# A change to a kernel

A Trainium2 kernel in Tile. Each change is traced through the code before it is run; then its result is given, and at the end why.

## The inputs

From the reference program:

~~~python
D_MODEL = 1024
BATCH = 1
SEQ = 512
DEPTH = 2
CHUNK = 64
Q_BLOCK = 128
PLE_DIM = 256
RMS_EPS = 1e-6
SB_HEADS = 8
SB_HEAD_DIM = 64
SB_WIDTH = SB_HEADS * SB_HEAD_DIM
DA_HEADS = 4
DA_HEAD_DIM = 64
DA_V_DIM = 2 * DA_HEAD_DIM
DA_QK_WIDTH = DA_HEADS * 2 * DA_HEAD_DIM
DA_WIDTH = DA_HEADS * DA_V_DIM
ROPE_THETA = 500000.0
ROPE_DIM = DA_HEAD_DIM // 4
N_GROUPS = 4
EXPERTS_PER_GROUP = 8
N_EXPERTS = N_GROUPS * EXPERTS_PER_GROUP
TOP_K = 2
EXPERT_HIDDEN = 256
MOE_BLOCK = 256
IN_SIZES = (SB_WIDTH, SB_WIDTH, SB_WIDTH, DA_QK_WIDTH, DA_QK_WIDTH, DA_WIDTH, D_MODEL, D_MODEL)
IN_WIDTH = sum(IN_SIZES)
IN_OFFSETS = tuple(int(o) for o in np.cumsum(IN_SIZES)[:-1])
kernel_name = "hybrid_stickbreak_diffattn_hmoe_block"
_drawn_inputs = setup_inputs
def setup_inputs(seed: int = 0) -> dict:
    key = jax.random.key(seed)
    ks = jax.random.split(key, 26)
    D = D_MODEL
    def nrm(k, shape, scale):
        return jax.random.normal(k, shape, jnp.float32) * scale
    def gain(k, shape):
        return 1.0 + 0.02 * jax.random.normal(k, shape, jnp.float32)
    offset = jax.random.randint(ks[2], (BATCH, 1), 0, 4096, dtype=jnp.int32)
    positions = (offset + jnp.arange(SEQ, dtype=jnp.int32)[None, :]).astype(jnp.int32)
    return {
        "x": nrm(ks[0], (BATCH, SEQ, D), 1.0),
        "p": nrm(ks[1], (DEPTH, BATCH, SEQ, PLE_DIM), 1.0),
        "positions": positions,
        "g_mix": gain(ks[3], (DEPTH, D)),
        "w_in": nrm(ks[4], (DEPTH, D, IN_WIDTH), D ** -0.5),
        "lam_q1": nrm(ks[5], (DEPTH, DA_HEAD_DIM), 0.1),
        "lam_k1": nrm(ks[6], (DEPTH, DA_HEAD_DIM), 0.1),
        "lam_q2": nrm(ks[7], (DEPTH, DA_HEAD_DIM), 0.1),
        "lam_k2": nrm(ks[8], (DEPTH, DA_HEAD_DIM), 0.1),
        "g_subln": gain(ks[9], (DEPTH, DA_V_DIM)),
        "w_br_a": nrm(ks[10], (DEPTH, SB_WIDTH, D), SB_WIDTH ** -0.5),
        "w_br_b": nrm(ks[11], (DEPTH, DA_WIDTH, D), DA_WIDTH ** -0.5),
        "w_o": nrm(ks[12], (DEPTH, D, D), D ** -0.5),
        "g_ffn": gain(ks[13], (DEPTH, D)),
        "w_router_group": nrm(ks[14], (DEPTH, D, N_GROUPS), D ** -0.5),
        "b_router_group": nrm(ks[15], (DEPTH, N_GROUPS), 0.01),
        "w_router_expert": nrm(ks[16], (DEPTH, D, N_EXPERTS), D ** -0.5),
        "b_router_expert": nrm(ks[17], (DEPTH, N_EXPERTS), 0.01),
        "w_exp_gate": nrm(ks[18], (DEPTH, N_EXPERTS, D, EXPERT_HIDDEN), D ** -0.5),
        "w_exp_up": nrm(ks[19], (DEPTH, N_EXPERTS, D, EXPERT_HIDDEN), D ** -0.5),
        "w_exp_down": nrm(ks[20], (DEPTH, N_EXPERTS, EXPERT_HIDDEN, D), EXPERT_HIDDEN ** -0.5),
        "g_ple": gain(ks[21], (DEPTH, D)),
        "w_ple": nrm(ks[22], (DEPTH, PLE_DIM, D), PLE_DIM ** -0.5),
        "w_ple_gate": nrm(ks[23], (DEPTH, D, D), D ** -0.5),
        "g_final": gain(ks[24], (D,)),
    }
def setup_inputs(seed=0):
    import zlib
    import numpy as np
    out = dict(_drawn_inputs(seed))
    spreads = {}
    factors = {'b_router_group': 4.077, 'g_ple': 15.944, 'g_final': 8.113, 'b_router_expert': 2.849}
    for name, (base, spread) in spreads.items():
        noise = np.random.default_rng([zlib.crc32(name.encode()), seed]).standard_normal(out[name].shape)
        drawn = base * np.exp(spread * noise) if base else spread * noise
        out[name] = __import__('jax').numpy.asarray(drawn.astype(out[name].dtype))
    for name, factor in factors.items():
        out[name] = (out[name] * factor).astype(out[name].dtype)
    return out
~~~

## The kernel

This version passes the check below. Parts that the changes do not touch are left out, as marked.

~~~python
import math
from contextlib import ExitStack
import numpy as np
import concourse.bass as bass
import concourse.tile as tile
from concourse import mybir
from concourse.bass import ds
from concourse._compat import with_exitstack
F32 = mybir.dt.float32
F32R = mybir.dt.float32r
BF = mybir.dt.bfloat16
I32 = mybir.dt.int32
AF = mybir.ActivationFunctionType
OP = mybir.AluOpType
AX = mybir.AxisListType
PSUM = bass.MemoryType.PSUM
DRAM = bass.MemoryType.DRAM
L = 2
S = 512
D = 1024
NT = S // 128
KT = D // 128
EPS = 1e-6
NG = 4
# ... lines 25 to 46 stand in the diff
    return r
class Pair:
    def __init__(self, hi, lo):
        self.hi, self.lo = hi, lo
    def __getitem__(self, key):
        return Pair(self.hi[key], self.lo[key])
@with_exitstack
def trunk(ctx: ExitStack, tc: tile.TileContext, a, out):
    nc = tc.nc
    const = ctx.enter_context(tc.tile_pool(name="const", bufs=1))
    base = -(-nc.sbuf_base // 64) * 64
    nc.alloc_sbuf_tensor("arena", [128, 19 * 2048], F32, align_bytes=64)
    taken = [0]
    ps = ctx.enter_context(tc.tile_pool(name="ps", bufs=1, space=PSUM))
# ... lines 61 to 67 stand in the diff
        taken[0] += 1
        return nc.alloc_sbuf_tensor_at(f"{name}{taken[0]}", shape, dt, offset=base + int(i * 8192)).ap()
    def place(i):
# ... lines 71 to 73 left out
    def slot(i, shape, dt, name):
        if i == 20:
            return places[0].tile(shape, dt, name=name, tag="s20", bufs=1)
        return at(place(i), shape, dt, name)
    def p_proj():
        return ps.tile([128, 512], F32, name="proj", tag="proj", bufs=2)
    def p_z():
        return ps.tile([128, 512], F32, name="z", tag="z", bufs=4)
    def p_av():
        return ps.tile([128, 512], F32, name="av", tag="av", bufs=2)
    def mm3(o, lhs, rhs, start, stop, **kw):
        nc.tensor.matmul(o, lhs.hi, rhs.hi, start=start, stop=False, **kw)
        nc.tensor.matmul(o, lhs.hi, rhs.lo, start=False, stop=False, **kw)
        return nc.tensor.matmul(o, lhs.lo, rhs.hi, start=False, stop=stop, **kw)
# ... lines 88 to 90 left out
    def warm(n):
        p = p_z()
        for i in range(n):
            last = nc.tensor.matmul(p, onesb, onesb[:, None, :].to_broadcast([128, 4, 128]), start=True, stop=True)
        return last
    def f(ap):
        return ap.bitcast(F32)
    split_lo = [None]
    def split(src, dst, scale=None, eng=nc.vector):
        if scale is None:
            r = nc.scalar.activation(dst.hi, src, AF.Copy)
            split_lo[0] = eng.tensor_tensor(dst.lo, src, f(dst.hi), op=OP.subtract)
        else:
            r = nc.scalar.activation(dst.hi, src, AF.Copy, scale=scale)
            nc.vector.scalar_tensor_tensor(dst.lo, src, scale, f(dst.hi), op0=OP.mult, op1=OP.subtract)
        return r
    def sigmoid(dst, src):
        nc.scalar.activation(dst, src, AF.Abs)
        nc.scalar.activation(dst, dst, AF.Exp, scale=-1.0)
        nc.scalar.activation(dst, dst, AF.Ln, bias=1.0)
        nc.vector.scalar_tensor_tensor(dst, src, 0.0, dst, op0=OP.min, op1=OP.subtract)
        return nc.scalar.activation(dst, dst, AF.Exp)
    nc.scalar.preload_act_table_set("natural_log_exp_and_others")
    tmpc = ExitStack()
    temp = tmpc.enter_context(tc.tile_pool(name="temp", bufs=1, side="right"))
    ident = const.tile([128, 128], F32, name="ident")
    nc.vector.memset(ident, 0.0)
    nc.gpsimd.affine_select(ident, ident, pattern=[[1, 128]], compare_op=OP.not_equal, fill=1.0,
                            base=0, channel_multiplier=-1)
    identb = const.tile([128, 128], BF, name="identb")
    nc.vector.tensor_copy(identb, ident)
    scr = temp.tile([128, 128], F32, name="scr")
    nc.vector.memset(scr, -1.0)
    negones = const.tile([128, 128], F32R, name="negones")
    nc.vector.tensor_copy(negones, scr)
    scr2 = temp.tile([128, 128], F32, name="scr2")
    nc.gpsimd.affine_select(scr2, scr, pattern=[[-1, 128]], compare_op=OP.is_ge, fill=0.0,
                            base=0, channel_multiplier=1)
    negtri = const.tile([128, 128], F32R, name="negtri")
# ... lines 130 to 132 left out
    onesb = const.tile([128, 128], BF, name="onesb")
    nc.vector.memset(onesb, 1.0)
    later = temp.tile([128, 128], F32, name="later")
    nc.gpsimd.affine_select(later, ones, pattern=[[1, 128]], compare_op=OP.is_gt, fill=0.0,
# ... lines 137 to 149 stand in the diff
    nc.vector.memset(qrow, 0.0)
    nc.vector.memset(qrow[0:1, :64], 1.0)
    krow = const.tile([128, 128], BF, name="krow")
    nc.vector.memset(krow, 0.0)
    nc.vector.memset(krow[0:1, 64:], NEG)
    zrow = const.tile([1, NT * (NG + NE)], BF, name="zrow")
    nc.vector.memset(zrow, 0.0)
    mhalf = const.tile([128, 1], F32, name="mhalf")
    nc.vector.memset(mhalf, -0.5)
    epsc = const.tile([128, 1], F32, name="epsc")
    nc.vector.memset(epsc, EPS)
# ... lines 161 to 175 stand in the diff
    rb = const.tile([128, L, NG + NE], F32, name="rb")
    gb = const.tile([128, D], F32, name="gb")
    gcol = const.tile([128, 2, KT], F32, name="gcol")
    rs = const.tile([128, NT], F32, name="rs")
    cos = const.tile([128, NT, 8], F32, name="cos")
    sin = const.tile([128, NT, 8], F32, name="sin")
    def rotary(temp, after):
        posi = temp.tile([128, NT], I32, name="posi")
        nc.sync.dma_start(posi, a["pos"])
        with tc.issue_after(after.ins):
# ... lines 186 to 223 left out
        nc.vector.tensor_reduce(lsum, lprod, axis=AX.X, op=OP.add)
# ... lines 225 to 230 left out
    npool = ctx.enter_context(tc.tile_pool(name="norm", bufs=1))
    normed = [None]
    def norm(src, gain):
        pool = npool
        ss = pool.tile([128, 1], F32, name="ss", tag="ss", bufs=4)
        xs = pool.tile([128, D], F32, name="xs", tag="xs", bufs=2)
        nc.scalar.activation(xs, src, AF.Square, accum_out=ss)
# ... lines 238 to 249 left out
    class Halves:
        def __init__(self, s, name):
            self.t = [Pair(slot(s[h], [128, 4, 512], F32R, f"{name}h{h}"),
                           slot(s[2 + h], [128, 4, 512], F32R, f"{name}l{h}")) for h in range(2)]
# ... lines 254 to 259 left out
        def __init__(self, srcs, raws, his=(7, 8), pieces=1, first=(), eng=nc.vector, pool=(), depth=None, quick=()):
            self.pool, self.pooled = pool, None
            self.eng = eng
            self.first = first
            self.srcs, self.raw, self.low, self.done, self.i = srcs, {}, {}, {}, 0
            self.raws, self.his, self.pieces = raws, his, pieces
            self.depth = depth or len(raws)
            self.quick = quick
            self.nsplit = 0
        def load(self, i, eng=nc.sync, parts=1):
            if i < len(self.srcs) and i not in self.raw:
                src, shape = self.srcs[i][:2]
                s = self.raws[i % len(self.raws)]
                self.raw[i] = slot(s, list(shape), F32, "raw")
                self.low[i] = None if s == 20 else slot(s, list(shape), F32R, "wlo")
                for c in range(parts):
                    n = shape[1] // parts
                    self.loaded = eng.dma_start(self.raw[i][:, c * n:(c + 1) * n], src[:, c * n:(c + 1) * n])
                if len(self.srcs[i]) > 2 and self.srcs[i][2] is not None:
                    gain = self.srcs[i][2][:, :, None].to_broadcast(list(shape))
                    nc.gpsimd.tensor_tensor(self.raw[i], self.raw[i], gain, op=OP.mult)
# ... lines 281 to 285 left out
        def split(self, i, part=None, one=None):
# ... lines 287 to 332 left out
        def get(self, ahead=1):
            self.i += 1
            for j in range(ahead + 1):
                self.split(self.i - 1 + j)
            return self.done[self.i - 1]
        def ahead(self, less=0, split=False):
            if split:
                for j in range(len(self.his) - less):
                    self.split(self.i + j)
            for i in range(self.i, min(self.i + self.depth, len(self.srcs))):
                s = [self.raws[j % len(self.raws)] for j in range(i + 1)]
                if s[-1] in s[self.i - less:-1]:
                    break
                self.load(i)
    streams = [Stream([(a["win"][l, c], (128, KT, 256)) for c in range(20)]
                      + [(a["wo"][l, c], (128, KT, 256)) for c in range(4)], (5, 4, 9), pieces=2, first=(17, 15), eng=nc.gpsimd, quick=((8,0),(8,1),(9,0)))
               for l in range(L)]
    for l in range(L):
# ... lines 351 to 353 left out
        ws2 = Stream([(a["wple"][l], (128, 2, D))] + [(a["wpg"][l, c], std, gcol[:, 1]) for c in range(4)], (10, 6, 4, 9), pieces=4, first=(5,))
        if l == 0:
# ... lines 356 to 358 left out
            wk = first.enter_context(tc.tile_pool(name="first", bufs=1))
# ... lines 360 to 370 left out
        wk = work.enter_context(tc.tile_pool(name=f"att{l}", bufs=1))
# ... lines 372 to 395 left out
            def __init__(self, i, kl):
                u = slot(17 + i % 2, [128, 4, 512], F32R, "qk")
                self.q, self.k, self.kl = (u[:, 0], u[:, 1]), (u[:, 2], u[:, 3]), kl
# ... lines 399 to 565 left out
        for h in range(4):
            av = p_av()
            es = [da_scores(qk, 0), da_scores(qk, 1)]
# ... lines 569 to 594 left out
        wk = work.enter_context(tc.tile_pool(name=f"mrg{l}", bufs=1))
# ... lines 596 to 598 left out
        for dt in range(KT):
            w = ws1.get()
            sg = npool.tile([128, 2, 512], F32, name="sg", tag="xs", bufs=2)
            sg = [sg[:, 0], sg[:, 1]]
# ... lines 603 to 607 left out
            for j, (yT, nm) in enumerate(((yaT, "bra"), (ybT, "brb"))):
                raw = wk.tile([128, 4, 128], F32, name="brw", tag="brw", bufs=3)
# ... lines 610 to 613 left out
                p = p_av()
                mm(p, lambda k: br[:, k], lambda k: yT[:, k], 4)
                nc.vector.tensor_tensor(sg[j], sg[j], p, op=OP.mult)
            nc.vector.tensor_tensor(sg[0], sg[0], sg[1], op=OP.add)
            split(sg[0], mT[dt // 4][:, dt % 4])
        x = [slot(13 + h, [128, 2, D], F32, f"x{h}") for h in range(2)]
# ... lines 620 to 625 left out
        nc.vector.tensor_tensor(rw, rw, gcol[:, 0, :, None].to_broadcast([128, KT, NG + NE]), op=OP.mult)
        work.close()
        work = ctx.enter_context(ExitStack())
        keep = work.enter_context(tc.tile_pool(name=f"moe{l}", bufs=1))
# ... lines 630 to 649 stand in the diff
            eq = wk.tile(shape, F32, name=f"{nm}{t0}")
            nc.vector.tensor_tensor(eq, src, m[:, :, :, None].to_broadcast(shape), op=OP.is_equal)
            eqf = eq.rearrange("p t g e -> p (t g) e")
            io = iota32[:, None, :n].to_broadcast([128, shape[1] * groups, n])
            nc.vector.scalar_tensor_tensor(eqf, eqf, -99.0, io, op0=OP.mult, op1=OP.add)
            mi = wk.tile(shape[:3], F32, name=f"{nm}i{t0}")
            nc.vector.tensor_reduce(mi, eq, axis=AX.X, op=OP.min)
            nc.vector.tensor_tensor(oh, eq, mi[:, :, :, None].to_broadcast(shape), op=OP.is_equal)
        last_place = [None]
        def route(t0, t1):
            ts = slice(t0, t1)
            n = t1 - t0
            wide = [128, n, NG, EG]
            el = lg[:, ts, NG:].rearrange("p t (g e) -> p t g e", g=NG)
            oh = [wk.tile(wide, F32, name=f"oh{i}{t0}") for i in range(2)]
            first_max(el, top[:, 0, ts], oh[0], t0, t1, NG, EG, "ra")
            first_max(lg[:, ts, None, :NG], gmx[:, ts, None], goh[:, ts, None], t0, t1, 1, NG, "rg")
            e2 = wk.tile(wide, F32, name=f"rest{t0}")
            flat = "p t g e -> p t (g e)"
            nc.vector.scalar_tensor_tensor(e2.rearrange(flat), oh[0].rearrange(flat), NEG, lg[:, ts, NG:],
                                           op0=OP.mult, op1=OP.add)
            first_max(e2, top[:, 1, ts], oh[1], t0, t1, NG, EG, "rb")
# ... lines 672 to 695 stand in the diff
        ssq = wk.tile([128, NT, 3], F32, name="ssq")
        xs, spare = {}, None
        def part(t, i, cols=None):
            c0, n = cols or PARTS[i]
            xc = x[:, t][:, c0 * 256:(c0 + n) * 256]
            junk = wk.tile([128, 512], F32, name="junk", tag="junk", bufs=1)[:, :n * 256]
            nc.scalar.activation(junk, xc, AF.Square, accum_out=ssq[:, t, i:i + 1])
            first = 0 if spare else 1
            if i == first:
                xs[t] = (spare or npool).tile([128, D], F32, name="xs", tag="xs", bufs=4 if spare else 2)
            if i >= first:
                cs = slice(0 if i == first else c0 * 256, (c0 + n) * 256)
                nc.gpsimd.tensor_tensor(xs[t][:, cs], x[:, t][:, cs], gb[:, cs], op=OP.mult)
        def rstd(t):
            ss = wk.tile([128, 1], F32, name="ss", tag="ss", bufs=2)
            nc.vector.tensor_reduce(ss, ssq[:, t], axis=AX.X, op=OP.add)
# ... lines 712 to 715 left out
        def turned(t, i):
            c0, n = PARTS[i]
            pt = p_z()[:, :n * 256]
# ... lines 719 to 731 left out
        for half in range(2):
            ws = [ws1.get(), ws1.get(0)]
            for cc, t in PAIRED if half else [(c, t) for c in range(2) for t in range(NT)]:
# ... lines 735 to 743 left out
                if untold:
                    unsummed.append(turned(*untold.pop(0)))
                if c:
                    part(t, c - 1)
                if c < 3:
                    if c:
                        untold.append((t, c - 1))
# ... lines 751 to 753 left out
                while unsummed:
                    logits(*unsummed.pop(0))
                last_logits = logits(*turned(t, c - 1))
# ... lines 757 to 763 stand in the diff
                if t:
                    route(0 if t == 1 else t, t + 1)
        low.close()
        xgs = work.enter_context(tc.tile_pool(name=f"rows{l}", bufs=1, side="right"))
        places[0] = xgs
        ring = [gb] + [npool.tile([128, D], F32, name="ring", tag="xs", bufs=2) for i in range(2)]
        turns = [0]
# ... lines 771 to 798 stand in the diff
        nc.scalar.activation(gx, gx, AF.Exp)
        gp = wt("gp", [128, NT])
        nc.vector.tensor_reduce(gp, gx, axis=AX.X, op=OP.add)
        dm = wt("dm", [128, NT, NG])
        nc.vector.tensor_tensor(dm, top[:, 1], top[:, 0], op=OP.subtract)
        nc.vector.tensor_tensor(dm, dm, goh, op=OP.mult)
        m2 = wt("m2", [128, NT])
        nc.vector.tensor_reduce(m2, dm, axis=AX.X, op=OP.add)
        nc.scalar.activation(m2, m2, AF.Exp)
        m1 = wt("m1", [128, NT])
        nc.vector.tensor_scalar(m1, m2, 1.0, None, op0=OP.add)
        nc.vector.tensor_tensor(gp, gp, m1, op=OP.mult)
# ... lines 811 to 884 stand in the diff
                wa = wk.tile([128, 4, 512], F32, name="fwa")
# ... lines 886 to 892 stand in the diff
                nc.vector.tensor_scalar(cnt, cnt, 1.0, None, op0=OP.add)
                for t in range(NT):
                    tl = ring[1]
                    nc.sync.dma_start(tl, td[t * 128:(t + 1) * 128, :])
                    tT = ring[2].rearrange("p (k n) -> p k n", k=KT)
                    for h, p in transposed(tl):
                        nc.vector.tensor_copy(tT[:, 4 * h:4 * h + 4], p)
                    col = wk.tile([128, NE], F32, name="col")
                    nc.vector.tensor_tensor(col, ovg[:, t], oh, op=OP.mult)
                    cs = wk.tile([128, 1], F32, name="cs")
                    nc.vector.tensor_reduce(cs, col, axis=AX.X, op=OP.add)
# ... lines 904 to 910 stand in the diff
                        nc.tensor.transpose(pt[:, c * 128:(c + 1) * 128], sg[:, c * 128:(c + 1) * 128], ident)
                    nc.scalar.activation(hid, pt[:, :256].rearrange("p (c n) -> p c n", c=2), AF.Copy)
                    for h in range(2):
                        py = p_av()
                        for c in range(2):
                            nc.tensor.matmul(py, hid[:, c], wd[:, c, h * 512:(h + 1) * 512], start=c == 0, stop=c == 1)
                        xc = x[:, t][:, h * 512:(h + 1) * 512]
                        nc.vector.scalar_tensor_tensor(xc, py, cs, xc, op0=OP.mult, op1=OP.add)
# ... lines 919 to 1004 stand in the diff
        for t in range(NT):
            p = p_z()
            for k in range(2):
# ... lines 1008 to 1036 stand in the diff
            r = rs[:, t:t + 1]
            nc.scalar.activation(r, ss, AF.Ln, scale=1.0 / D, bias=epsc[:, 0:1])
            nc.scalar.activation(r, r, AF.Exp, scale=-0.5)
# ... lines 1040 to 1047 stand in the diff
        work = ctx.enter_context(ExitStack())
        wk = work.enter_context(tc.tile_pool(name=f"ple{l}", bufs=1))
        ssq = wk.tile([128, NT, 3], F32, name="ssq2")
        nc.vector.memset(ssq, 0.0)
        xs, spare = {}, wk
        for half in range(2):
            ws = [ws2.get(), ws2.get(0)]
            if half:
                if l + 1 < L:
                    odd[0] = not odd[0]
                    for i in range(2):
                        streams[l + 1].split(i)
                    odd[0] = not odd[0]
            banks = {}
            for cc, t in PAIRED:
# ... lines 1063 to 1079 left out
                    s = wk.tile([128, 512], F32, name="ps", tag="ps", bufs=3)[:, :n]
# ... lines 1081 to 1091 left out
                if c == 3:
                    r = rstd(t)
                    rows = slice(t * 128, (t + 1) * 128)
# ... lines 1095 to 1108 left out
class XTile:
    def __init__(self, halves):
        self.h = halves
# ... lines 1112 to 1114 left out
def _layout(i):
# ... lines 1116 to 1127 left out
    wgu = np.concatenate([wg, wu], 3).reshape(L, NE, 2, 4, 128, 2 * HID).transpose(0, 1, 2, 4, 3, 5)
    wdn = np.asarray(i["w_exp_down"]).reshape(L, NE, 2, 128, D).transpose(0, 1, 3, 2, 4)
# ... lines 1130 to 1168 left out
~~~

## The check

Each version is built for the chip and then run in the instruction-level simulator with its race detector on. The run must end, and the outputs must be finite and agree with the reference within bounds. A version can fail by a data race, a semaphore race, a deadlock, NaN or inf, wrong values, a read of memory that it has not written, or a refusal by the build. The simulator fills memory that was never written with NaN and refuses most reads of bytes that still belong to an earlier tile. Tile gives a tile its slot at its first write; tiles of one tag take their slots in the order in which the code first writes them, while other ready work may be reordered; a deadlock over slots is found when the kernel is built.

## Change 1, to the kernel above

~~~diff
--- before.py
+++ after.py
@@ -25,22 +25,22 @@
 EG = 8
 NE = NG * EG
 HID = 256
-CAP = 112
+CAP = 64
 NP = NE // 2
-BIG = 1024.0
+BIG = 2048.0
 NEG = -1e30
 INV_FREQ = [1.0, 0.1939227432012558, 0.03760603070259094, 0.007292664609849453,
             0.0014142135623842478, 0.00027424818836152554, 5.3182957344688475e-05,
             1.0313385246263351e-05]
 PAIRED = [(0, 0), (0, 1), (1, 0), (1, 1), (0, 2), (1, 2), (0, 3), (1, 3)]
 PARTS = [(0, 2), (2, 1), (3, 1)]
-EXPERT_SLOTS = [0, 1, 2, 3, 11, 12, 15, 16, 10, 6, 5, 4, 17, 20, 18, 9]
-def parted(i):
-    return i % 2 == 1 and i != 3
-def expert_slots():
+EXPERT_SLOTS = [0, 1, 2, 3, 15, 16, 11, 12, 10, 6, 17, 18, 5, 4, 9, 7, 8, 20]
+LAST_FREE = {10, 6, 4, 9, 5, 7, 8, 11, 12}
+SPILL_AT = 8
+def expert_slots(n):
     q, r = list(EXPERT_SLOTS), []
-    for k in range(3 * NE):
-        s = next(s for s in q if s != 20 or k % 3 == 1 and k >= 13 and not parted((k - 4) // 3))
+    for k in range(n):
+        s = next(s for s in q if k < n - 18 or s not in LAST_FREE)
         q.remove(s)
         q.append(s)
         r.append(s)
@@ -61,7 +61,7 @@
     dram = ctx.enter_context(tc.tile_pool(name="dram", bufs=1, space=DRAM))
     td = dram.tile([S, D], F32, name="td")
     xd = dram.tile([S, D], F32, name="xd")
-    ybuf = dram.tile([NP * CAP, D], F32, name="ybuf")
+    ybuf = dram.tile([2 * S, D], F32, name="ybuf")
     odd = [False]
     places = [None]
     def at(i, shape, dt, name):
@@ -137,13 +137,6 @@
                             base=0, channel_multiplier=-1)
     laterb = const.tile([128, 128], BF, name="laterb")
     nc.vector.tensor_copy(laterb, later)
-    nonesb = const.tile([128, 128], BF, name="nonesb")
-    nc.vector.memset(nonesb, -1.0)
-    nlaterb = const.tile([128, 128], BF, name="nlaterb")
-    nc.vector.tensor_scalar(nlaterb, later, -1.0, None, op0=OP.mult)
-    lastrow = const.tile([1, NE], BF, name="lastrow")
-    nc.vector.memset(lastrow, 0.0)
-    nc.vector.memset(lastrow[:, NP:], float(CAP - 1))
     maskb = const.tile([128, 128], BF, name="maskb")
     nc.vector.tensor_scalar(maskb, later, -1.0, -NEG, op0=OP.add, op1=OP.mult)
     qrow = const.tile([128, 128], BF, name="qrow")
@@ -161,15 +154,11 @@
     iota32 = const.tile([128, NE], F32, name="iota32")
     nc.gpsimd.iota(iota32, pattern=[[1, NE]], base=0, channel_multiplier=0,
                    allow_small_or_imprecise_dtypes=True)
-    iotac = const.tile([128, NP], F32, name="iotac")
-    nc.vector.tensor_scalar(iotac, iota32[:, :NP], float(CAP), None, op0=OP.mult)
-    rown = const.tile([128, 1], F32, name="rown")
-    nc.gpsimd.iota(rown, pattern=[[1, 1]], base=0, channel_multiplier=1, allow_small_or_imprecise_dtypes=True)
     iotarow = const.tile([128, CAP], F32, name="iotarow")
     nc.gpsimd.iota(iotarow, pattern=[[1, CAP]], base=0, channel_multiplier=0,
                    allow_small_or_imprecise_dtypes=True)
-    tokm = const.tile([128, NT], F32, name="tokm")
-    nc.gpsimd.iota(tokm, pattern=[[128, NT]], base=-int(BIG), channel_multiplier=1,
+    tokm = const.tile([128, 2, NT], F32, name="tokm")
+    nc.gpsimd.iota(tokm, pattern=[[S, 2], [128, NT]], base=-int(BIG), channel_multiplier=1,
                    allow_small_or_imprecise_dtypes=True)
     sub = const.tile([128, L], F32, name="sub")
     rw = const.tile([128, KT, NG + NE], F32, name="rw")
@@ -630,20 +619,20 @@
         routing = ctx.enter_context(ExitStack())
         wk = routing.enter_context(tc.tile_pool(name=f"route{l}", bufs=1))
         def wt(name, shape, dt=F32):
-            return (keep if name in ("idx", "slots", "gm2", "cint", "fo", "rt", "gate", "cnts", "own", "fop") else wk).tile(shape, dt, name=name)
+            return (keep if name in ("idx", "dst", "gm2", "cint", "fo", "rt", "gate", "cnts", "spl", "spi", "one64") else wk).tile(shape, dt, name=name)
         lg = wt("lg", [128, NT, NG + NE])
         gmx = wt("gmx", [128, NT])
         top = wt("top", [128, 2, NT, NG])
         goh = wt("goh", [128, NT, NG])
         fo = wt("fo", [128, 2, NT, NE], BF)
-        fop = wt("fop", [128, 2, NT, NP], BF)
-        tok = wt("tok", [128, 2, NT, NP], F32R)
+        fob = wt("fob", [128, NT, NE], BF)
+        tok = wt("tok", [128, 2, NT, NE])
         tmp = wt("tmp", [128, 2, NT, NE])
         rt = wt("rt", [128, 2, NT])
-        oc = wt("oc", [128, 2, NT, CAP], F32R)
+        oc = wt("oc", [128, 2, NT, CAP])
         pr = ps.tile([128, 512], F32, name="rank", tag="av", bufs=2)
         rk = pr[:, :(NT + 1) * NE].rearrange("p (t e) -> p t e", e=NE)
-        pi = ps.tile([128, 512], F32, name="places", tag="av", bufs=2)[:CAP, :NP]
+        pi = ps.tile([128, 512], F32, name="places", tag="av", bufs=2)[:, :NP]
         def first_max(src, m, oh, t0, t1, groups, n, nm):
             shape = [128, t1 - t0, groups, n]
             nc.vector.tensor_reduce(m, src, axis=AX.X, op=OP.max)
@@ -672,24 +661,24 @@
             gb4 = goh[:, ts, :, None].to_broadcast(wide)
             for i in range(2):
                 nc.vector.tensor_tensor(fo[:, i, ts].rearrange("p t (g e) -> p t g e", g=NG), oh[i], gb4, op=OP.mult)
+            nc.vector.tensor_tensor(fob[:, ts], fo[:, 0, ts], fo[:, 1, ts], op=OP.add)
             for t in range(t0, t1):
-                nc.tensor.matmul(rk[:, t], onesb[0:1], lastrow, start=True, stop=False, skip_group_check=True)
-                for tt, i in [(tt, i) for tt in range(t + 1) for i in range(2)]:
-                    for b, (one_, later_) in enumerate(((onesb, laterb), (nonesb, nlaterb))):
-                        es = slice(b * NP, (b + 1) * NP)
-                        nc.tensor.matmul(rk[:, t, es], later_ if tt == t else one_, fo[:, i, tt, es], start=False,
-                                         stop=b == 1 and tt == t and i == 1, skip_group_check=True)
-            nc.vector.tensor_tensor(fop[:, :, ts], fo[:, :, ts, :NP], fo[:, :, ts, NP:], op=OP.add)
-            nc.vector.tensor_tensor(tok[:, :, ts], fop[:, :, ts],
-                                    tokm[:, None, ts, None].to_broadcast([128, 2, n, NP]), op=OP.mult)
+                for tt in range(t + 1):
+                    nc.tensor.matmul(rk[:, t], laterb if tt == t else onesb, fob[:, tt], start=tt == 0, stop=tt == t,
+                                     skip_group_check=True)
+            nc.vector.tensor_tensor(tok[:, :, ts], fo[:, :, ts],
+                                    tokm[:, :, ts, None].to_broadcast([128, 2, n, NE]), op=OP.mult)
             nc.vector.tensor_tensor(tmp[:, :, ts], fo[:, :, ts], rk[:, None, ts].to_broadcast([128, 2, n, NE]), op=OP.mult)
             nc.vector.tensor_reduce(rt[:, :, ts], tmp[:, :, ts], axis=AX.X, op=OP.add)
             nc.vector.tensor_tensor(oc[:, :, ts], iotarow[:, None, None, :].to_broadcast([128, 2, n, CAP]),
                                     rt[:, :, ts, None].to_broadcast([128, 2, n, CAP]), op=OP.is_equal)
             for t in range(t0, t1):
                 for i in range(2):
-                    last_place[0] = nc.tensor.matmul(pi, oc[:, i, t], tok[:, i, t], start=i + t == 0,
-                                                     stop=i == 1 and t == NT - 1)
+                    for b in range(2):
+                        last_place[0] = nc.tensor.matmul(pi[b * CAP:(b + 1) * CAP], oc[:, i, t],
+                                                         tok[:, i, t, b * NP:(b + 1) * NP], start=i + t == 0,
+                                                         stop=i == 1 and t == NT - 1, tile_position=(0, b * CAP),
+                                                         skip_group_check=True)
         plog = p_z()[:, :NT * (NG + NE)]
         nc.tensor.matmul(plog, zrow[:, :128], zrow, start=True, stop=False, skip_group_check=True)
         plog = plog.rearrange("p (t e) -> p t e", t=NT)
@@ -757,7 +746,7 @@
                 r = rstd(t)
                 last_act = nc.scalar.activation(xs[t], xs[t], AF.Copy, scale=r)
                 nc.vector.scalar_tensor_tensor(lg[:, t], plog[:, t], r, rb[:, l], op0=OP.mult, op1=OP.add)
-                last_td = nc.sync.dma_start(td[t * 128:(t + 1) * 128, :], xs[t])
+                last_td = nc.scalar.dma_start(td[t * 128:(t + 1) * 128, :], xs[t])
                 if t == NT - 1:
                     with tc.issue_after(last_logits.ins):
                         warm(12)
@@ -771,28 +760,50 @@
         def row_place():
             turns[0] += 1
             return ring[(turns[0] - 1) % 4]
-        idx = wt("idx", [CAP, NP], I32)
-        nc.vector.tensor_scalar(idx, pi, BIG, 0.0, op0=OP.add, op1=OP.max)
+        def rows(dst, place, gone):
+            pf = keep.tile(list(place.shape), F32, name="pf")
+            nc.vector.tensor_scalar(pf, place, BIG, 0.0, op0=OP.add, op1=OP.max)
+            nc.vector.tensor_copy(dst, pf)
+            ge = keep.tile(list(place.shape), F32, name="ge")
+            nc.vector.tensor_scalar(ge, pf, float(S), -float(S), op0=OP.is_ge, op1=OP.mult)
+            nc.vector.tensor_tensor(gone, pf, ge, op=OP.add)
+        idx = wt("idx", [128, NP], I32)
+        dst = wt("dst", [128, NP], I32)
+        rows(dst, pi, idx)
         with tc.issue_after(last_place[0].ins):
             for t in range(NT):
-                for i in range(2):
-                    nc.tensor.matmul(rk[:, NT], onesb, fo[:, i, t], start=t + i == 0, stop=t + i == NT)
+                nc.tensor.matmul(rk[:, NT], onesb, fob[:, t], start=t == 0, stop=t == NT - 1)
         with tc.issue_after(last_place[0].ins):
             warm(16)
-        cnts = wt("cnts", [128, 2, NP])
-        nc.vector.tensor_copy(cnts, rk[:, NT].rearrange("p (b n) -> p b n", b=2))
-        both = wt("both", [128, NP])
-        nc.vector.tensor_tensor(both, cnts[:, 0], cnts[:, 1], op=OP.add)
-        cmax = wt("cmax", [128, 1])
-        nc.vector.tensor_reduce(cmax, both, axis=AX.X, op=OP.max)
+        cnts = wt("cnts", [128, NE])
+        nc.vector.tensor_copy(cnts, rk[:, NT])
+        cm = wt("cm", [128, 2])
+        nc.vector.tensor_reduce(cm[:, 0:1], cnts, axis=AX.X, op=OP.max)
+        spl = wt("spl", [128, NE])
+        nc.vector.tensor_scalar(spl, cnts, cm[:, 0:1], None, op0=OP.is_equal)
+        nc.vector.scalar_tensor_tensor(spl, spl, -99.0, iota32, op0=OP.mult, op1=OP.add)
+        sid = wt("sid", [128, 1])
+        nc.vector.tensor_reduce(sid, spl, axis=AX.X, op=OP.min)
+        nc.vector.tensor_scalar(spl, spl, sid, None, op0=OP.is_equal)
+        rest = wt("rest", [128, NE])
+        nc.vector.scalar_tensor_tensor(rest, spl, -BIG, cnts, op0=OP.mult, op1=OP.add)
+        nc.vector.tensor_reduce(cm[:, 1:2], rest, axis=AX.X, op=OP.max)
         cint = wt("cint", [128, 1], I32)
-        counted = nc.vector.tensor_copy(cint, cmax)
+        nc.vector.scalar_tensor_tensor(cint, cm[:, 0:1], -float(CAP), cm[:, 1:2], op0=OP.add, op1=OP.max)
+        spi = wt("spi", [128, 1], I32)
+        nc.vector.tensor_scalar(spi, sid, 99.0, None, op0=OP.add)
         def fetch(e):
             g = row_place()
             gi = nc.gpsimd.indirect_dma_start(
-                out=g[:CAP], out_offset=None, in_=td,
-                in_offset=bass.IndirectOffsetOnAxis(ap=idx[:, e:e + 1], axis=0), bounds_check=S - 1, oob_is_err=False)
+                out=g[:len_of(e)], out_offset=None, in_=td,
+                in_offset=bass.IndirectOffsetOnAxis(ap=where_of(e, idx), axis=0), bounds_check=S - 1, oob_is_err=False)
             return g, gi
+        units = list(range(SPILL_AT)) + [None] + list(range(SPILL_AT, NP))
+        sidx = [None, None]
+        def len_of(e):
+            return CAP if e is None else 128
+        def where_of(e, ix):
+            return (sidx[ix is dst][:, 0:1]) if e is None else ix[:, e:e + 1]
         gs = [fetch(0)]
         gx = wt("gx", [128, NT, NG])
         nc.vector.tensor_tensor(gx, lg[:, :, :NG], gmx[:, :, None].to_broadcast([128, NT, NG]), op=OP.subtract)
@@ -811,74 +822,89 @@
         gate = wt("gate", [128, 2, NT])
         nc.vector.reciprocal(gate[:, 0], gp)
         nc.vector.tensor_tensor(gate[:, 1], gate[:, 0], m2, op=OP.mult)
-        def down_hi():
-            return xgs.tile([128, 2, D], F32R, name="dhi", tag="dhi", bufs=1)
-        order = []
-        experts = [j + b * NP for j in range(NP) for b in range(2)]
-        for i in range(NE + 1):
-            if i < NE:
-                order += [(a["wgu"][l, experts[i], h], (128, 4, 512)) for h in range(2)]
-            if i:
-                order.append((a["wdn"][l, experts[i - 1]], (128, 2, D), None) + ((down_hi,) if parted(i - 1) else ()))
-        we = Stream(order, expert_slots(), pieces=2, depth=len(EXPERT_SLOTS))
-        for i in range(13):
-            we.load(i)
-        with tc.issue_after(last_td.ins):
-            we.load(14)
-        with tc.issue_after(gs[0][1].ins):
-            we.load(15, nc.gpsimd)
-        one = keep.tile([128, 1], F32, name="one")
-        nc.vector.memset(one, 1.0)
-        with tc.issue_after(last_act.ins):
+        def flat(src):
+            return src.rearrange("o p k n -> (o p) k n")
+        spill = [None]
+        def sides(u):
+            return [(None, 0)] if u is None else [(u, 0), (u + NP, CAP)]
+        def chunk(e, part):
+            if e is None:
+                return flat(a["wdn"][l, ds(spill[0], 1)]) if part == 2 else flat(a["wgu"][l, ds(spill[0], 1), part])
+            return a["wdn"][l, e] if part == 2 else a["wgu"][l, e, part]
+        class Chunks:
+            def __init__(self):
+                self.order, self.i, self.n = [], 0, 0
+                for k in range(len(units) + 1):
+                    if k < len(units):
+                        self.order += [(e, h) for h in range(2) for e, _ in sides(units[k])]
+                    if k:
+                        self.order += [(e, 2) for e, _ in sides(units[k - 1])]
+                self.slots = expert_slots(len(self.order))
+                self.tiles = []
+            def load(self, eng=nc.sync):
+                e, part = self.order[self.n]
+                w = slot(self.slots[self.n], [128, 2, D] if part == 2 else [128, 4, 512], F32, "raw")
+                self.loaded = eng.dma_start(w, chunk(e, part))
+                self.tiles.append(w)
+                self.n += 1
+            def ahead(self, most=999):
+                while self.n < min(most, len(self.order)) and self.slots[self.n] not in self.slots[self.i:self.n]:
+                    if self.order[self.n][0] is None and spill[0] is None:
+                        break
+                    self.load()
+            def get(self):
+                self.i += 1
+                return self.tiles[self.i - 1]
+        we = Chunks()
+        we.ahead(EXPERT_SLOTS.index(20))
+        def spilled(pool):
+            pl = pool.tile([128, 2 * NT, NE], F32, name="pl")
+            nc.vector.tensor_tensor(pl, fo.rearrange("p i t n -> p (i t) n"),
+                                    spl[:, None, :].to_broadcast([128, 2 * NT, NE]), op=OP.mult)
+            sp = pool.tile([128, 2, NT], F32, name="sp")
+            nc.vector.tensor_reduce(sp.rearrange("p i t -> p (i t)"), pl, axis=AX.X, op=OP.add)
+            nc.vector.scalar_tensor_tensor(sp, rt, 2.0 * CAP, sp, op0=OP.is_lt, op1=OP.mult)
+            bad = pool.tile([128, 2, NT], F32, name="bad")
+            nc.vector.tensor_scalar(bad, rt, float(CAP), None, op0=OP.is_ge)
+            nc.vector.tensor_tensor(sp, sp, bad, op=OP.mult)
+            nc.vector.tensor_tensor(bad, bad, sp, op=OP.subtract)
+            return sp, bad
+        def after():
+            sp, bad = spilled(keep)
+            nc.vector.tensor_scalar(bad, bad, -1.0, 1.0, op0=OP.mult, op1=OP.add)
+            nc.vector.tensor_tensor(gm2, gate, bad, op=OP.mult)
+            nc.vector.scalar_tensor_tensor(sp, rt, -float(CAP - 1), sp, op0=OP.add, op1=OP.mult)
+            nc.vector.tensor_scalar(sp, sp, -1.0, None, op0=OP.add)
+            os = keep.tile([128, 2, NT, CAP], F32, name="os")
+            nc.vector.tensor_tensor(os, iotarow[:, None, None, :].to_broadcast([128, 2, NT, CAP]),
+                                    sp[:, :, :, None].to_broadcast([128, 2, NT, CAP]), op=OP.is_equal)
+            p = p_av()[:CAP, 0:1]
+            for t in range(NT):
+                for i in range(2):
+                    nc.tensor.matmul(p, os[:, i, t], tokm[:, i, t:t + 1], start=i + t == 0, stop=i + t == NT)
             for i in range(2):
-                we.split(i, "hi")
-        def unfit(pool, dst):
-            bound = pool.tile([128, 2, NP], F32, name="bound")
-            nc.vector.tensor_scalar(bound[:, 0], cnts[:, 1], -1.0, float(CAP), op0=OP.mult, op1=OP.add)
-            nc.vector.tensor_copy(bound[:, 1], cnts[:, 0])
-            lim = pool.tile([128, 2, 2, NT], F32, name="lim")
-            for k in range(2):
-                pl = pool.tile([128, 2 * NT, NP], F32, name="pl")
-                nc.vector.tensor_tensor(pl, fop.rearrange("p i t n -> p (i t) n"),
-                                        bound[:, k, None, :].to_broadcast([128, 2 * NT, NP]), op=OP.mult)
-                nc.vector.tensor_reduce(lim[:, k].rearrange("p i t -> p (i t)"), pl, axis=AX.X, op=OP.add)
-            nc.vector.tensor_tensor(dst, rt, lim[:, 0], op=OP.is_ge)
-            nc.vector.tensor_tensor(lim[:, 1], rt, lim[:, 1], op=OP.is_lt)
-            nc.vector.tensor_tensor(dst, dst, lim[:, 1], op=OP.mult)
-        def after():
-            fits = keep.tile([128, 2, NT], F32, name="fits")
-            unfit(keep, fits)
-            nc.vector.tensor_scalar(fits, fits, -1.0, 1.0, op0=OP.mult, op1=OP.add)
-            nc.vector.tensor_tensor(gm2, gate, fits, op=OP.mult)
-            ex = keep.tile([128, 2, NT], F32, name="ex")
-            pl = keep.tile([128, 2 * NT, NP], F32, name="pl")
-            nc.vector.tensor_tensor(pl, fop.rearrange("p i t n -> p (i t) n"),
-                                    iotac[:, None, :].to_broadcast([128, 2 * NT, NP]), op=OP.mult)
-            nc.vector.tensor_reduce(ex.rearrange("p i t -> p (i t)"), pl, axis=AX.X, op=OP.add)
-            nc.vector.tensor_tensor(ex, rt, ex, op=OP.add)
-            nc.vector.tensor_tensor(slots, ex, fits, op=OP.mult)
+                sidx[i] = keep.tile([CAP, 1], I32, name=f"sidx{i}")
+            rows(sidx[1], p, sidx[0])
         gm2 = wt("gm2", [128, 2, NT])
-        slots = wt("slots", [128, 2, NT], I32)
-        own = wt("own", [128, 2, NP])
-        for b, op in enumerate((OP.is_gt, OP.is_le)):
-            nc.vector.tensor_scalar(own[:, b], cnts[:, 0], rown, None, op0=op)
         routing.close()
-        def act(wk, p, n, mine=1.0, bufs=2):
+        def act(wk, p, n, bufs=2):
             sg = wk.tile([128, HID], F32, name="sgm", tag="sgm", bufs=bufs)[:n]
-            last_exp = sigmoid(sg, p[:, :HID])
+            sigmoid(sg, p[:, :HID])
             nc.vector.tensor_tensor(sg, sg, p[:, :HID], op=OP.mult)
-            return sg, (last_exp, nc.vector.scalar_tensor_tensor(sg, sg, mine, p[:, HID:], op0=OP.mult, op1=OP.mult))
+            nc.vector.tensor_tensor(sg, sg, p[:, HID:], op=OP.mult)
+            return sg
         rv = nc.values_load(cint[0:1, 0:1], min_val=0, max_val=S)
         with tc.If(rv > CAP), tc.tile_pool(name=f"over{l}", bufs=1) as wk:
-            govr = wk.tile([128, 2, NT], F32, name="govr")
-            unfit(wk, govr)
+            _, govr = spilled(wk)
             nc.vector.tensor_tensor(govr, govr, gate, op=OP.mult)
+            nc.vector.memset(ring[1], 0.0)
+            for t in range(2 * NT):
+                nc.sync.dma_start(ybuf[t * 128:(t + 1) * 128, :], ring[1])
             ovg = wk.tile([128, NT, NE], F32, name="ovg")
             ov2 = wk.tile([128, NT, NE], F32, name="ov2")
             for i, o in enumerate((ovg, ov2)):
                 nc.vector.tensor_tensor(o, fo[:, i], govr[:, i, :, None].to_broadcast([128, NT, NE]), op=OP.mult)
             nc.vector.tensor_tensor(ovg, ovg, ov2, op=OP.add)
-            nc.vector.memset(one, 1.0)
             cnt = wk.tile([128, 1], F32, name="cnt")
             nc.vector.memset(cnt, 0.0)
             with tc.For_i(0, NE, 1) as ev:
@@ -886,7 +912,7 @@
                 nc.sync.dma_start(wa, a["wgu"][l, ds(ev, 1), 0].rearrange("o p k n -> (o p) k n"))
                 wb = slot(20, [128, 4, 512], F32, "fwb")
                 nc.sync.dma_start(wb, a["wgu"][l, ds(ev, 1), 1].rearrange("o p k n -> (o p) k n"))
-                wd = f(down_hi())
+                wd = xgs.tile([128, 2, D], F32, name="fwd", tag="dhi", bufs=1)
                 nc.sync.dma_start(wd, a["wdn"][l, ds(ev, 1)].rearrange("o p k n -> (o p) k n"))
                 oh = wk.tile([128, NE], F32, name="foh")
                 nc.vector.tensor_scalar(oh, iota32, cnt, None, op0=OP.is_equal)
@@ -904,7 +930,7 @@
                     p = p_proj()
                     for k in range(KT):
                         nc.tensor.matmul(p, tT[:, k], (wa, wb)[k // 4][:, k % 4], start=k == 0, stop=k == KT - 1)
-                    sg, _ = act(wk, p, 128, bufs=1)
+                    sg = act(wk, p, 128, bufs=1)
                     pt = p_z()
                     hid = wk.tile([128, 2, 128], F32, name="fhid")
                     for c in range(2):
@@ -919,86 +945,72 @@
         work2 = ctx.enter_context(ExitStack())
         wk = work2.enter_context(tc.tile_pool(name=f"exp{l}", bufs=1))
         ring.append(wk.tile([128, D], F32, name="ring"))
-        def turn(g):
+        def turn(g, n):
             gT = []
             for h in range(2):
-                gT.append(wk.tile([128, 2, 4, CAP], F32R, name="gT", tag="gT", bufs=3))
-                gT[h] = Pair(gT[h][:, 0], gT[h][:, 1])
-                p = p_z()
+                gT.append(wk.tile([128, 4, 128], F32, name="gT", tag="gT", bufs=4)[:, :, :n])
+                p = p_av()
                 for k in range(4):
-                    nc.tensor.transpose(p[:, k * CAP:(k + 1) * CAP], g[:CAP, (4 * h + k) * 128:(4 * h + k + 1) * 128],
-                                        ident[:CAP, :CAP])
-                split(p[:, :4 * CAP].rearrange("p (k n) -> p k n", k=4), gT[h])
+                    nc.tensor.transpose(p[:, k * n:(k + 1) * n], g[:n, (4 * h + k) * 128:(4 * h + k + 1) * 128],
+                                        ident[:n, :n])
+                src = p[:, :4 * n].rearrange("p (k n) -> p k n", k=4)
+                if h:
+                    nc.vector.tensor_copy(gT[h], src)
+                else:
+                    nc.scalar.activation(gT[h], src, AF.Copy)
             return gT
-        last_up = [None]
-        def up(gT, mine):
-            p = p_proj()[:CAP, :]
+        def up(u, gT):
+            p = p_proj()[:len_of(u), :]
             for h in range(2):
-                w = we.get()
+                ws = [we.get() for _ in sides(u)]
                 for k in range(4):
-                    last_up[0] = mm3(p, gT[h][:, k], w[:, k], h + k == 0, h + k == 4)
+                    for (_, r), w in zip(sides(u), ws):
+                        nc.tensor.matmul(p[r:r + CAP], gT[h][:, k, r:r + CAP], w[:, k], start=h + k == 0, stop=h + k == 4,
+                                         tile_position=(0, r), skip_group_check=True)
                 we.ahead()
-            with tc.high_priority():
-                return act(wk, p, CAP, mine)
-        def finish(j, b, sg, py):
-            w = we.get()
+            return act(wk, p, len_of(u))
+        def finish(u, sg):
+            n = len_of(u)
+            ws = [we.get() for _ in sides(u)]
             pt = p_z()
             for c in range(2):
-                nc.tensor.transpose(pt[:, c * CAP:(c + 1) * CAP], sg[:, c * 128:(c + 1) * 128], ident[:CAP, :CAP])
-            pt = pt[:, :2 * CAP].rearrange("p (c n) -> p c n", c=2)
-            hid = wk.tile([128, 2, 2, CAP], F32R, name="hid", tag="hid", bufs=1)
-            if isinstance(w, Pair):
-                hid = Pair(hid[:, 0], hid[:, 1])
-                split(pt, hid)
-            else:
-                hid = f(hid[:, 0])
-                nc.scalar.activation(hid, pt, AF.Copy)
-            y = row_place()[:CAP] if b else None
-            done = []
+                nc.tensor.transpose(pt[:, c * n:(c + 1) * n], sg[:, c * 128:(c + 1) * 128], ident[:n, :n])
+            hid = wk.tile([128, 2, 128], F32, name="hid", tag="hid", bufs=2)[:, :, :n]
+            nc.scalar.activation(hid, pt[:, :2 * n].rearrange("p (c n) -> p c n", c=2), AF.Copy)
+            y = row_place()[:n]
             for h in range(2):
+                py = p_z()[:n, :]
                 for c in range(2):
-                    part = nc.tensor.matmul if not isinstance(w, Pair) else mm3
-                    part(py[h], hid[:, c], w[:, c, h * 512:(h + 1) * 512], start=b + c == 0, stop=b + c == 2,
-                         skip_group_check=True)
-                if b and h:
-                    done.append(nc.vector.tensor_copy(y[:, 512:], py[h]))
-                elif b:
-                    done.append(nc.scalar.activation(y[:, :512], py[h], AF.Copy))
+                    for (_, r), w in zip(sides(u), ws):
+                        nc.tensor.matmul(py[r:r + CAP], hid[:, c, r:r + CAP], w[:, c, h * 512:(h + 1) * 512], start=c == 0,
+                                         stop=c == 1, tile_position=(0, r), skip_group_check=True)
+                if h:
+                    nc.vector.tensor_copy(y[:, 512:], py)
+                else:
+                    nc.scalar.activation(y[:, :512], py, AF.Copy)
             we.ahead()
-            if b:
-                nc.scalar.dma_start(ybuf[j * CAP:(j + 1) * CAP, :], y)
-            return done
-        we.split(0, "lo", one)
-        gs.append(fetch(1))
-        with tc.issue_after(gs[1][1].ins):
-            we.split(1, "lo")
-        we.load(13)
-        curT, last = turn(gs[0][0]), None
-        for i in range(NE):
-            j, b = divmod(i, 2)
-            if i == 1:
-                after()
-            if b == 0 and j + 2 < NP:
-                gs.append(fetch(j + 2))
-            if b and j + 1 < NP:
-                with tc.issue_after(last_up[0].ins) if i == 1 else ExitStack():
-                    nxtT = turn(gs[j + 1][0])
-            if i == NE - 2:
+            return nc.gpsimd.indirect_dma_start(
+                out=ybuf, out_offset=bass.IndirectOffsetOnAxis(ap=where_of(u, dst), axis=0), in_=y, in_offset=None,
+                bounds_check=2 * S - 1, oob_is_err=False)
+        after()
+        spill[0] = nc.values_load(spi[0:1, 0:1], engines=(mybir.EngineType.SP,), min_val=0, max_val=NE - 1)
+        gs.append(fetch(units[1]))
+        curT, last = turn(gs[0][0], 128), None
+        for i, u in enumerate(units):
+            if i + 2 < len(units):
+                gs.append(fetch(units[i + 2]))
+            if i + 1 < len(units):
+                nxtT = turn(gs[i + 1][0], len_of(units[i + 1]))
+            if i == len(units) - 1:
                 praw = row_place().rearrange("p (t n) -> p t n", t=NT)
-                with tc.issue_after(we.loaded.ins):
-                    nc.sync.dma_start(praw, a["p"][l])
-            before = i and acted
-            sg, acted = up(curT, own[:CAP, b, j:j + 1])
+                nc.sync.dma_start(praw, a["p"][l])
+            sg = up(u, curT)
             if last:
                 finish(*last)
-            py = last[3] if b else [p_z()[:CAP, :] for h in range(2)]
-            last = (j, b, sg, py)
-            if b:
-                curT = nxtT
-        done = finish(*last)
-        with tc.issue_after(we.loaded.ins), tc.issue_after((we.pooled or gs[-1][1]).ins):
-            for i in range(4):
-                ws2.load(i)
+            last, curT = (u, sg), nxtT
+        finish(*last)
+        for i in range(4):
+            ws2.load(i)
         work2.close()
         pT = xgs.tile([128, 2, 2, 512], F32R, name="pT", tag="dhi", bufs=1)
         pT = Pair(pT[:, 0], pT[:, 1])
@@ -1008,29 +1020,22 @@
                 nc.tensor.transpose(p[:, k * 128:(k + 1) * 128], praw[:, t, k * 128:(k + 1) * 128], ident)
             ts = slice(t * 128, (t + 1) * 128)
             split(p[:, :256].rearrange("p (k n) -> p k n", k=2), pT[:, :, ts])
-        with tc.issue_after(before[0].ins), tc.issue_after(before[1].ins):
-            wp = ws2.get(0)
-        with tc.issue_after(done[0].ins), tc.issue_after(done[1].ins):
-            ws2.split(1)
+        wp = ws2.get(0)
+        ws2.split(1)
         pp = [slot(11 + h, [128, 2, D], F32, f"pp{h}") for h in range(2)]
         for t in range(NT):
             for h in range(2):
                 p = p_proj()
                 mm(p, lambda k: pT[:, k, t * 128:(t + 1) * 128], lambda k: wp[:, k, h * 512:(h + 1) * 512], 2)
                 nc.scalar.activation(pp[t // 2][:, t % 2, h * 512:(h + 1) * 512], p, AF.Copy)
-        with tc.issue_after(done[0].ins), tc.issue_after(done[1].ins):
-            ws2.ahead(0, True)
+        ws2.ahead(0, True)
         nc.sync.dma_start(gb, a["gains"][3 * l + 3])
         gT = Halves([15, 16, 17, 18], "gT")
         for t in range(NT):
             ygs = slot(t, [128, 2, D], F32, "yg")
+            got = nc.sync.dma_start(ygs, ybuf.rearrange("(i t p) d -> t p i d", i=2, p=128)[t])
             for i in range(2):
-                yg = ygs[:, i]
-                got = nc.gpsimd.indirect_dma_start(
-                    out=yg, out_offset=None, in_=ybuf,
-                    in_offset=bass.IndirectOffsetOnAxis(ap=slots[:, i, t:t + 1], axis=0),
-                    bounds_check=NP * CAP - 1, oob_is_err=False)
-                nc.vector.scalar_tensor_tensor(x[:, t], yg, gm2[:, i, t:t + 1], x[:, t], op0=OP.mult, op1=OP.add)
+                nc.vector.scalar_tensor_tensor(x[:, t], ygs[:, i], gm2[:, i, t:t + 1], x[:, t], op0=OP.mult, op1=OP.add)
             xs = npool.tile([128, D], F32, name="xs", tag="xs", bufs=2)
             ss = npool.tile([128, 1], F32, name="ss", tag="ss", bufs=4)
             nc.scalar.activation(xs, x[:, t], AF.Square, accum_out=ss)
@@ -1040,8 +1045,7 @@
             turn_in(x[:, t], gT, t)
         if l + 1 < L:
             odd[0] = not odd[0]
-            with tc.issue_after(got.ins):
-                streams[l + 1].load(0, nc.gpsimd)
+            streams[l + 1].load(0, nc.gpsimd)
             odd[0] = not odd[0]
         work2.close()
         work.close()
~~~

### Trace

1. Hunks in the diff's order.
- Constants: `CAP` 64, `BIG` 2048, an 18-slot rotation with 7, 8 and 18 added, and `LAST_FREE`.
- `ybuf` becomes `[2*S, D]`, one row per (choice, token).
- Consts `nonesb`, `nlaterb`, `lastrow`, `iotac`, `rown` go. `tokm` becomes `[128, 2, NT]`.
- Routing: `fob`, plain ranks in `rk`, and `pi` on 128 partitions through two column tiles.
- The `td` store moves to the ACT queue.
- `rows`, `dst`, the spilled expert `sid`/`spi`, `cint`.
- `Chunks` replaces the expert `Stream`; `spilled`, `after`, `sidx`.
- The `If` block zeroes `ybuf`.
- The expert loop runs 17 units in fp32, with scatters to `ybuf`.
- The tail uses plain reads of `ybuf`, with several `issue_after` removed.

2. Ranks. `start=tt == 0, stop=tt == t` for each `rk[:, t]`, all in one bank. t=0 is one matmul; t=3 is four, three with `onesb` and one with `laterb`. Does the start of `rk[:, 3]` clear `has_written` bits under an open `rk[:, 2]`? Its first operand `fob[:, 0]` is ready early, so the order matters. Tile gives two TensorE instructions on one bank of a tensor queue order, and the code writes group 2 whole before group 3. A cleared bit on a finished group does no harm, as bits and not data are cleared. `fob` holds 0 or 1 because a token's two experts differ, so bf16 is exact.

3. `pi`. For b=0 the output is `pi[0:64]`, for b=1 `pi[64:128]`, both with `start=i + t == 0`. Would the second start wipe the first group? The Trainium skill's PSUM page limits the zero region to the bank times the quadrants written: quadrants 0–1 against 2–3. They are independent. The tile position (0, 64) agrees with the output's start partition. Both operands are now F32, so the float32r operands are gone from the column tiling.

4. Indices. `tokm` is i*512 + t*128 + p − 2048. A filled place gives `pf` = 0..1023, and `dst` is that row. `gone` subtracts 512 once when `pf` ≥ 512, giving the token 0..511. An empty place gives 0 → 2048: `dst` 2048 > 1023 is skipped, `idx` 1536 > 511 is skipped. Row b*64+c of column j belongs to expert j+16b, which `sides(u)` matches with `(u, 0), (u + NP, CAP)`.

5. Spill. `spl` = one-hot(max)·−99 + iota; its minimum is id−99, and `spi` adds 99. `spl` is then rewritten as a one-hot. `cint` = max(cm0−64, cm1). With counts 100 and 60 it is 60, so no `If`, and the 36 extra rows fit in 64. With 130 and 50 it is 66, so the `If` runs. `spilled` sets `sp` for 64 ≤ rt < 128 on that expert and `bad` for the rest. In `after`, (rt−63)·1−1 = rt−64, else −1, which matches no iota. The stop `i + t == NT` is met only at i=1, t=3. Consistent.

6. Is every row of `ybuf` written before the plain read? If no `If` runs, each of the 1024 pairs has rt < 64 or is spilled, so one scatter writes its row. Otherwise `ybuf[t * 128:(t + 1) * 128, :]` for eight t is zeroed first, from `ring[1]` after its memset, and `gm2` is 0 for the overflow. The read `"(i t p) d -> t p i d"` names rows i*512+t*128+p, and dim 0 of the SBUF side is the partition. `ybuf` is a Tile DRAM tile, so zeroing, scatters and reads are ordered by tracking.

7. Chunks. n = 16·6+3 = 99. `we.ahead(17)` loads chunks 0–16; chunk 17 gets slot 20 and loads after the `If`, which uses slot 20 itself. Get order: `up` takes h0 sides then h1 sides, `finish` takes the downs of the unit before; `order` is built so. A get of an unloaded chunk? Each `ahead` runs after the matmuls of the chunks got, and its test looks only at `slots[i:n]`. Neighbours have different slots, so the next pair is always loadable. From k=81 nine slots remain, {0,1,2,3,15,16,17,18,20}, enough for the pair needed. The None chunks begin at 46, and the break before `spill[0]` exists touches only calls that precede the load. The dynamic DMA is on `nc.sync`, and the register is loaded on SP.

8. Are slots 7, 8, 5, 4, 9, 17 and 18 free at the first loads? `ws1`'s last `get` is emitted earlier, so those readers come before in program order. The address tracking of the arena tensors is in the builder, and overlap is what the whole arena uses.

9. Ring. Fetch 0 takes ring[0], fetch 1 ring[1] after the append of ring[3], then ring[2], ring[3]. y(0) is turn 5, ring[0]; fetch 4 is ring[1], whose `turn` was emitted at i=0. Last: fetch 16 is turn 30, ring[1]; y(14) turn 32, ring[3], whose unit 15 was turned at i=14. `praw` is turn 33, ring[0] = `gb`, which outlives `work2.close()`, and `gb` is reloaded after `praw`'s transposes.

10. Gathered rows that are skipped keep older bytes. Does garbage spread? In `up` a gathered row becomes a column of the stationary operand and one output row only; in `finish` likewise, and its `dst` is out of bounds. The transposes move it as data. ring[3] is a new tile whose rows 112–127 are newly read; what stood at those addresses cannot be formed from the printed lines. This remains a small risk.

11. PSUM and tags. `turn` fills 4·128 = 512 columns, one bank. `gT` has 4 buffers for two units of two; `sgm` and `hid` 2 each; z needs 3 of 4 per `finish`. In `p_proj` the two starts hit different quadrants, as in step 3. No cycle over slots shows. `after`'s `p_av` waits for `pr` and `pi`, whose last reads come before it.

12. Names and lifetimes. `spl`, `spi`, `dst`, `fo`, `rt`, `gate` are in `keep`; `fob`, `cm`, `sid`, `rest` are last used before `routing.close()`. The later `rows = slice(...)` shadows the function, but `def rows` runs again in layer 1 before its use. `pf` and `ge` are reused under one tag after their readers.

13. Space. `keep` grows by about 2.2 KB (`os` 2048, `pl` 1024), the `exp` pool shrinks from 18688 to 16384 bytes, and consts shrink by about 0.8 KB. The whole total cannot be formed.

14. The removed `issue_after` lines order issue only; data order stays with the tile tracking. The ACT-queue `td` store is read by `fetch`, tracked through the DRAM tile.

15. No fault was found. The riskiest new access is the plain read of all 1024 `ybuf` rows, closed by the scatter of every pair and by the zeroing in the `If`. Residual risk lies in stale gather rows, space, and fp32 column tiles. The forecast is a pass.

Verdict before the run: it passes the check (chance of passing: 77 in 100).

### Result

The version passed the check. It also gave the right result on a Trainium2 chip.

## Why change 1 passed

A near version deadlocked:

~~~text
DeadlockException: Deadlock detected!
Tile fwb_4901 (needed by I-4857, BassTileConditionalBlock from kernel.py::897) is waiting for a slot of tag 's20' of pool 'rows0' (bufs=1); all of that tag's slots are held by raw_4839.
If the tiles on a line above must be live at the same time, raise bufs= for their tag or give some of them another tag.
  line 1169, in kernel: with tile.TileContext(nc) as tc:
~~~

From that version to this one:

~~~diff
--- before.py
+++ after.py
@@ -848,6 +848,6 @@
                 self.tiles.append(w)
                 self.n += 1
-            def ahead(self):
-                while self.n < len(self.order) and self.slots[self.n] not in self.slots[self.i:self.n]:
+            def ahead(self, most=999):
+                while self.n < min(most, len(self.order)) and self.slots[self.n] not in self.slots[self.i:self.n]:
                     if self.order[self.n][0] is None and spill[0] is None:
                         break
@@ -857,5 +857,5 @@
                 return self.tiles[self.i - 1]
         we = Chunks()
-        we.ahead()
+        we.ahead(EXPERT_SLOTS.index(20))
         def spilled(pool):
             pl = pool.tile([128, 2 * NT, NE], F32, name="pl")
~~~

The place that could most easily have broken is slot 20. Of the slots that `slot()` hands out it alone is a Tile tile and not a piece of the arena: `places[0].tile(shape, dt, name=name, tag="s20", bufs=1)`. The `If` block takes the same slot for `wb = slot(20, [128, 4, 512], F32, "fwb")`.

`EXPERT_SLOTS` holds 18 entries with 20 last, so chunk 17 gets slot 20. `we.ahead(EXPERT_SLOTS.index(20))` stops at `most` = 17: chunks 0 to 16 are loaded before the block, and chunk 17 only by a later `we.ahead()` in the expert loop. By then `fwb` has been used.

The near version called `we.ahead()` there. With `self.i` at 0, it loads 18 chunks before a slot repeats, chunk 17 among them. That `raw` tile is freed by its matmuls, which come after the block; the block needs the one slot first. The message says this: `fwb_4901` waits for tag `s20`, "held by raw_4839". That `raw_4839` is chunk 17 follows from the code.

The earlier kernel had slot 20 at index 13, loaded 0 to 12, 14 and 15 before the block, and called `we.load(13)` after it.

The rule, from code and message: with `bufs=1`, a tile whose readers follow the block and cannot be reordered ahead of it must not take the slot before it when the block takes that slot for another tile.

The trace in hindsight. Step 7 decided it: "chunk 17 gets slot 20 and loads after the `If`, which uses slot 20 itself". The recounts agree: 99 chunks, None chunks from 46, nine slots from k=81, `exp` pool 18688 to 16384 bytes. One detail is false: step 1 says that 7, 8 and 18 were added to the rotation, but the earlier `EXPERT_SLOTS` already held 18, so only 7 and 8 are new; nothing later in the trace rests on this. Step 7 does not say that an early load would deadlock, and step 15 ranks the `ybuf` read above it. Step 8 rests on address tracking not printed, and step 10 on a guess about stale rows. The pass settles space, the fp32 column tiles and the stale gather rows for this run's inputs; the chip run also gave the right result. Which side of the `If` those inputs took is not printed.

To carry over. When a prefetch before a conditional block is deepened, find the chunk that lands in a `bufs=1` tag the block also uses, and check that its load comes after the block if its readers do.
